# A change to a kernel

A Trainium2 kernel in Tile. Each change is traced through the code before it is run; then its result is given, and at the end why.

## The inputs

From the reference program:

~~~python
D_MODEL = 1024
BATCH = 1
SEQ = 256
DEPTH = 1
MEM_LEN = 256
POOL_WINDOWS = (2, 4, 8, 16)
POOL_GROUPS = 4
POOL_GROUP_DIM = D_MODEL // 8
POOL_DIM = POOL_GROUPS * POOL_GROUP_DIM
MLA_HEADS = 8
QK_NOPE_DIM = 128
QK_ROPE_DIM = 64
V_HEAD_DIM = 128
Q_LORA_RANK = 384
KV_LORA_RANK = 256
MLA_V_DIM = MLA_HEADS * V_HEAD_DIM
ROPE_THETA = 10000.0
Q_BLOCK = 128
XATTN_HEADS = 4
XATTN_HEAD_DIM = 128
XATTN_DIM = XATTN_HEADS * XATTN_HEAD_DIM
N_BRANCHES = 3
IN_SPLIT_SIZES = (POOL_DIM, Q_LORA_RANK, KV_LORA_RANK, QK_ROPE_DIM, XATTN_DIM, N_BRANCHES * D_MODEL)
D_IN = sum(IN_SPLIT_SIZES)
N_GROUPS = 4
EXPERTS_PER_GROUP = 8
N_EXPERTS = N_GROUPS * EXPERTS_PER_GROUP
TOP_K = 2
D_EXPERT = D_MODEL // 4
MOE_BLOCK = 128
RMS_EPS = 1e-6
NEG_INF = -1e30
N_HEADS = 16
HEAD_DIM = D_MODEL // N_HEADS
N_MIXERS = 2
CHUNK = 64
LEFT_CHUNKS = 8
BAND = (LEFT_CHUNKS + 1) * CHUNK
REL_CLIP = 128
N_REL = (CHUNK - 1) + REL_CLIP + 1
N_A_LAYERS = (DEPTH + N_MIXERS - 1) // N_MIXERS
def setup_inputs(seed=0):
    out = dict(first_inputs(seed))
    for name, value in second_inputs(seed + 1).items():
        if name != "x":
            out[name + "_2"] = value
    return out
def setup_inputs(seed=0):
    import zlib
    import numpy as np
    out = dict(_drawn_inputs(seed))
    spreads = {}
    factors = {'gate_b': 3.337,
     'mem_norm_g': 2.777,
     'b_router_group': 8.0,
     'b_router_expert': 2.71,
     'g_post_mix_2': 3.501,
     'g_pre_ffn_2': 3.595,
     'g_post_ffn_2': 4.84}
    for name, (base, spread) in spreads.items():
        noise = np.random.default_rng([zlib.crc32(name.encode()), seed]).standard_normal(out[name].shape)
        drawn = base * np.exp(spread * noise) if base else spread * noise
        out[name] = __import__('jax').numpy.asarray(drawn.astype(out[name].dtype))
    for name, factor in factors.items():
        out[name] = (out[name] * factor).astype(out[name].dtype)
    return out
~~~

## The kernel

This version passes the check below. Parts that the changes do not touch are left out, as marked.

~~~python
import math
from collections import deque
from contextlib import ExitStack
import numpy as np
import concourse.bass as bass
import concourse.tile as tile
from concourse import mybir
from concourse.bass import ds
from concourse._compat import with_exitstack
F32 = mybir.dt.float32
F32R = mybir.dt.float32r
BF = mybir.dt.bfloat16
I32 = mybir.dt.int32
AF = mybir.ActivationFunctionType
OP = mybir.AluOpType
AX = mybir.AxisListType.X
EPS = 1e-6
NEG = -1.0e30
CAP = 32
C_ID, C_IOTA, C_IOT0, C_INVF, C_MASK, C_LST, C_END = 0, 128, 160, 192, 224, 352, 480
GAINS = [("mix_norm_g", 1024), ("q_norm_g", 384), ("kv_norm_g", 256), ("mem_norm_g", 1024),
         ("ffn_norm_g", 1024), ("final_norm_g", 1024), ("g_pre_mix_2", 1024), ("g_post_mix_2", 1024),
         ("g_pre_ffn_2", 1024), ("g_post_ffn_2", 1024), ("b_router_group", 4), ("b_router_expert", 32)]
G_OFF = {}
_o = 0
for _n, _w in GAINS:
    G_OFF[_n] = (_o, _w)
    _o += _w
G_LEN = _o
def _chunk_list():
    r = np.arange
    c = [("kv", "w_in", 0, 8, r(896, 1152)), ("q0", "w_in", 0, 8, r(512, 768)),
         ("q1", "w_in", 0, 8, np.concatenate([r(768, 896), r(1152, 1216)])),
         ("uk", "w_uk", 0, 2, r(1024)), ("uv", "w_uv", 0, 2, r(1024)),
         ("uqr", "w_uq", 0, 3, np.concatenate([h * 192 + 128 + r(64) for h in range(8)])),
         ("uqn0", "w_uq", 0, 3, np.concatenate([h * 192 + r(128) for h in range(0, 4)])),
         ("uqn1", "w_uq", 0, 3, np.concatenate([h * 192 + r(128) for h in range(4, 8)])),
         ("mk0", "w_mem_kv", 0, 8, r(0, 256)), ("mk1", "w_mem_kv", 0, 8, r(256, 512)),
         ("xq0", "w_in", 0, 8, r(1216, 1472)), ("xq1", "w_in", 0, 8, r(1472, 1728)),
         ("u0", "w_in", 0, 8, r(0, 256)), ("u1", "w_in", 0, 8, r(256, 512)),
         ("mv0", "w_mem_kv", 0, 8, r(512, 768)), ("mv1", "w_mem_kv", 0, 8, r(768, 1024))]
    def gate(i, j):
        return [(f"ga{i}_{j}", "w_in", 0, 8, 1728 + i * 1024 + j * 256 + r(256))]
    c += gate(0, 0)
    for i, (n, src, kt) in enumerate((("brp", "w_br_pool", 4), ("brm", "w_br_mla", 8), ("brx", "w_br_mem", 4))):
        for j in range(4):
            if i < 2 or j < 3:
                c += gate(i + (j == 3), (j + 1) % 4)
            c += [(f"{n}{j}", src, 0, kt, j * 256 + r(256))]
            if i == 2 and j:
                c += [(f"wo{j - 1}", "w_out", (j - 1) * 256, 2, r(1024))]
    c += [("wo3", "w_out", 768, 2, r(1024))]
    b1 = len(c)
    def qkv(n, g):
        return [(f"b{n}{g}", "w_qkv_2", 0, 8, "qkv".index(n) * 1024 + g * 256 + r(256))]
    for g in range(4):
        c += qkv("k", g) + qkv("q", g) + qkv("v", g)
    for g in range(4):
        c += [(f"bo{g}", "w_o_2", g * 256, 2, r(1024))]
    for i in range(12):
        if i < 11:
            c += [(f"fg{i}", "w_gate_2", 0, 8, i * 256 + r(256)), (f"fu{i}", "w_up_2", 0, 8, i * 256 + r(256))]
        if i:
            c += [(f"fd{i - 1}", "w_down_2", (i - 1) * 256, 2, r(1024))]
    return c, b1
CHUNKS, N_B1 = _chunk_list()
C_OFF, _o = {}, 0
for _c in CHUNKS:
    _n, _w = _c[0], _c[3] * len(_c[4])
    if _n[:3] not in ("brp", "brx"):
        C_OFF[_n] = (_o, _w, 0, 1)
        _o += 128 * _w
    elif int(_n[3]) % 2 == 0:
        for _i in range(2):
            C_OFF[_n[:3] + str(int(_n[3]) + _i)] = (_o, _w, _i, 2)
        _o += 256 * _w
C_LEN = _o
def _constants():
    c = np.zeros((128, C_END), np.float32)
    i = np.arange(128)
    c[:, C_ID:C_ID + 128] = np.eye(128)
    c[:, C_MASK:C_MASK + 128] = np.where(i[None, :] <= i[:, None], 0.0, NEG)
    c[:, C_LST:C_LST + 128] = i[:, None] < i[None, :]
    c[:, C_IOTA:C_IOTA + 32] = np.arange(1, 33)
    c[:, C_IOT0:C_IOT0 + 32] = np.arange(32)
    c[:, C_INVF:C_INVF + 32] = (1.0 / (10000.0 ** (np.arange(0, 64, 2) / 64.0))).astype(np.float32)
    s = np.arange(256)
    pool = np.zeros((128, 4, 384), np.float32)
    for g, w in enumerate((2, 4, 8, 16)):
        d = s[None, :] - s[:, None]
        a = np.where((d >= 0) & (d < w), 1.0 / np.minimum(s + 1, w)[None, :], 0.0) - (d == 0)
        pool[:, g, :256] = a[:128]
        pool[:, g, 256:] = a[128:, 128:]
    return c, pool.reshape(128, 1536)
def layout(I):
    f = lambda n: np.ascontiguousarray(np.asarray(I[n]))
    W = {n: f(n)[0] for n in ("w_in", "w_uq", "w_uk", "w_uv", "w_mem_kv", "w_br_pool", "w_br_mla", "w_br_mem", "w_out",
                              "w_qkv_2", "w_o_2", "w_gate_2", "w_up_2", "w_down_2")}
    wd = np.empty(C_LEN, np.float32)
    for name, src, k0, kt, cols in CHUNKS:
        o, n, i, m = C_OFF[name]
        a = W[src][k0:k0 + kt * 128][:, cols].reshape(kt, 128, len(cols)).transpose(1, 0, 2)
        wd[o:o + 128 * n * m].reshape(128, m, n)[:, i] = a.reshape(128, n)
    turned = lambda n: np.ascontiguousarray(f(n)[0].reshape(256, 8, 128).transpose(2, 1, 0).reshape(128, 2048))
    c, pool = _constants()
    gb = f("gate_b")[0].reshape(3, 8, 128).transpose(2, 0, 1).reshape(128, 24)
    psc = f("pool_scale")[0].reshape(4, 128).T
    gmx, gme = (f(n)[0].reshape(8, 128).T for n in ("mix_norm_g", "mem_norm_g"))
    q, k = np.arange(128)[:, None], np.arange(128)[None, :]
    rb = f("rel_bias_2")[0]
    diag = rb[:, np.clip(q - k, -63, 128) + 63]
    diag = np.where((q < 64) & (k >= 64), np.float32(NEG), diag)
    off = rb[:, np.clip(q + 128 - k, -63, 128) + 63]
    bias = np.stack([off, diag], axis=2)
    return {
        "x": f("x")[0], "xT": turned("x"), "memT": turned("mem"),
        "pos": np.ascontiguousarray(f("positions")[0].reshape(2, 128).T),
        "wd": wd, "cst": c, "cpool": pool,
        "vecs": np.ascontiguousarray(np.concatenate([gb, psc, gmx, gme], axis=1)),
        "gains": np.concatenate([f(n).reshape(-1) for n, _ in GAINS]),
        "poolw": np.ascontiguousarray(f("pool_w")[0].transpose(1, 0, 2).reshape(128, 512)),
        "wr": np.ascontiguousarray(np.concatenate([f("w_router_group")[0], f("w_router_expert")[0]], axis=1).reshape(128, 288)),
        "bias": np.ascontiguousarray(bias.transpose(1, 0, 2, 3).reshape(128, 4096)),
        "weg": f("w_gate_e")[0], "weu": f("w_up_e")[0], "wed": f("w_down_e")[0],
    }
def body(ctx, tc, I, out, dbg=None, until=None, cfg=None):
    nc = tc.nc
    cfg = dict(dict(ia=0, ip=3, iw=(1, 3), io=2, s8=23, s4=2, s2=3, x1=2, s1=5, sm=16, la=2, la1=4, la2=2, la4=3, e2=2, e4=2, e5=4, laq=1, lq=(0, 1), lak=2, lav=2, warm=14, la3=(4, 5), dm=(17, 16, 12), d0=6, d1=3, d2=13, d3=14, at3=(1,0), db=14, d4=5, wide=2,
                    slow={"fg0", "fu0", "uqn1"}, native=set() | {f"eu{2 * i + 1}" for i in range(16)}), **(cfg or {}))
    dbg = dbg or {}
    SB = ctx.enter_context(tc.tile_pool(name="sb", bufs=1))
    PS = ctx.enter_context(tc.tile_pool(name="ps", bufs=8, space=bass.MemoryType.PSUM))
    ctx.enter_context(tc.manual_schedule())
    cnt = [0]
    def nm(s):
        cnt[0] += 1
        return f"{s}_{cnt[0]}"
    def slots(tag):
        def new(shape, dt=F32, name=tag):
            return SB.tile(shape, dt, tag=tag, bufs=cfg[tag], name=nm(name))
        return new
    s8, s4, s2, s1, sm = (slots(t) for t in ("s8", "s4", "s2", "s1", "sm"))
    def keep(shape, dt=F32, name="k"):
        n = nm(name)
        return SB.tile(shape, dt, tag=n, bufs=1, name=n)
    def bank(shape, dt=F32, name="ps"):
        return PS.tile(shape, dt, tag="ps", bufs=8, name=nm(name))
    def dump(name, t):
        if name in dbg:
            nc.gpsimd.dma_start(dbg[name], t)
    act, dve, pe, pool = nc.scalar, nc.vector, nc.tensor, nc.gpsimd
    def copy(eng, o, i):
        if eng is act:
            act.activation(o, i, AF.Copy)
        else:
            dve.tensor_copy(o, i)
    def split(hi, lo, src):
        act.activation(hi, src, AF.Copy)
        dve.tensor_sub(lo, src, hi.bitcast(F32))
    LAST = {f"ed{e}": None for e in range(28, 32)}
    bias = {}
    def load_bias(g, eng):
        bias[g] = s4([128, 4, 256], name="bias")
        eng.dma_start(bias[g].rearrange("p h k -> p (h k)"), I["bias"][:, 1024 * g:1024 * g + 1024])
    BY_K = {"kv", "q0", "q1", "mv0", "mv1", "u0", "u1", "bv0", "bv1", "bv2", "bv3", "fg0", "fu0"}
    class Stream:
        def __init__(self, items):
            self.items, self.raw, self.parts = items, {}, {}
            self.units, self.first = [], []
            for c, (n, ap, shape) in enumerate(items):
                self.first.append(len(self.units))
                whole = n[0] == "e" or n in cfg["native"] or int(np.prod(shape[1:])) <= 1024
                self.units += [(c, h, 1 if whole else 2) for h in range(1 if whole else 2)]
            self.nl = self.nu = self.i = 0
            self.depth, self.la, self.later = cfg["d0"], cfg["la"], None
        def load(self, pieces=1):
            n, ap, shape = self.items[self.nl]
            if self.nl in self.raw:
                self.nl += 1
                return
            t = s8([128, 2048], name="raw")
            w = ap.shape[1] // pieces
            if n in LAST:
                LAST[n] = [(v.rearrange("p (j n) -> p j n", j=2)) for v in (t, ap)]
                parts = [(n, 0, 512)] + [(m, c, 256) for c in (512, 768) for m in LAST if n == "ed31"]
                for m, c, w in parts:
                    o, i = LAST[m]
                    nc.sync.dma_start(o[:, :, c:c + w], i[:, :, c:c + w])
            else:
                for i in range(pieces):
                    nc.sync.dma_start(t[:, i * w:i * w + w], ap[:, i * w:i * w + w])
            self.raw[self.nl] = t
            if C_OFF.get(n, (0, 0, 0, 1))[3] == 2:
                self.raw[self.nl + 2] = t[:, w // 2:w]
            self.nl += 1
            if n in ("bq0", "bv0"):
                load_bias(int(n == "bv0"), nc.sync)
        def conv(self):
            c, h, nh = self.units[self.nu]
            n, ap, shape = self.items[c]
            if self.nl <= c:
                self.load()
            kt, w = shape[1], int(np.prod(shape[1:]))
            src = self.raw[c][:, :w].rearrange("p (k n) -> p k n", k=kt)
            if nh == 2:
                if n in BY_K:
                    src = src[:, h * kt // 2:(h + 1) * kt // 2]
                else:
                    src = src[:, :, h * (w // kt) // 2:(h + 1) * (w // kt) // 2]
            if n[0] == "e" or n in cfg["native"]:
                self.parts[self.nu] = (src,)
            else:
                kt, nw = src.shape[1:]
                t = s8([128, 2, 1024], F32R, name="hilo")
                hi, lo = (t[:, i, :kt * nw].rearrange("p (k n) -> p k n", k=kt) for i in range(2))
                act.activation(hi, src, AF.Copy)
                slow = n in cfg["slow"]
                if slow:
                    second = lambda: pool.tensor_tensor(out=lo, in0=src, in1=hi.bitcast(F32), op=OP.subtract)
                else:
                    second = lambda: dve.tensor_sub(lo, src, hi.bitcast(F32))
                if self.later is None or slow:
                    second()
                else:
                    self.later.append(second)
                self.parts[self.nu] = hi, lo
            if h == nh - 1:
                self.raw.pop(c)
            self.nu += 1
            while self.nl < min(c + 1 + self.depth, len(self.items)):
                self.load()
        def upto(self, n):
            while self.nu < min(n, len(self.units)):
                self.conv()
        def early(self, n):
            self.later = later = []
            self.upto(self.first[self.i + n])
            self.later = None
            return lambda: [f() for f in later]
        def halves(self, name):
            assert self.items[self.i][0] == name, (self.items[self.i][0], name)
            u = self.first[self.i]
            for h in range(self.units[u][2]):
                self.upto(u + h + 1 + self.la)
                yield self.parts.pop(u + h)
            self.i += 1
        def next(self, name):
            assert self.items[self.i][0] == name, (self.items[self.i][0], name)
            u = self.first[self.i]
            n = self.units[u][2]
            self.upto(u + n + self.la)
            self.i += 1
            return [self.parts.pop(u + h) for h in range(n)]
    def dense(cs):
        r = []
        for n, _, _, kt, cols in cs:
            o, w, i, m = C_OFF[n]
            r.append((n, I["wd"][o:o + 128 * w * m].rearrange("(p n) -> p n", p=128), (128, kt, len(cols))))
        return r
    def expert(n, e):
        j = 2 if n == "wed" else 8
        return [(f"e{n[2]}{e}", I[n][e].rearrange("(p j) f -> p (j f)", j=j), (128, j, 2048 // j))]
    items = dense(CHUNKS[:N_B1])
    for q in range(8):
        for n in ("weg", "weu", "wed"):
            for e in range(4 * q, 4 * q + 4):
                items += expert(n, e)
    items += dense(CHUNKS[N_B1:])
    W = Stream(items)
    def wide_row(name, t, eng):
        o, w = G_OFF[name]
        eng.dma_start(t, bass.AP(tensor=I["gains"].tensor, offset=I["gains"].offset + o, ap=[[0, 128], [1, w]]))
    def gain(name, eng=pool, t=None):
        t = s4([128, G_OFF[name][1]], name="g") if t is None else t
        wide_row(name, t, eng)
        return t
    def rsqrt(m, r=None):
        n = m.shape[-1]
        t, y = sm([128, n]), sm([128, n])
        r = sm([128, n]) if r is None else r
        dve.tensor_scalar(r.bitcast(I32), m.bitcast(I32), -0.5, 0x5F3759DF, op0=OP.mult, op1=OP.add)
        dve.tensor_mul(t, r, r)
        dve.tensor_mul(y, t, m)
        dve.scalar_tensor_tensor(y, y, -10.0 / 3, y, op0=OP.add, op1=OP.mult)
        dve.scalar_tensor_tensor(r, y, 5.0, r, op0=OP.add, op1=OP.mult)
        dve.tensor_mul(t, r, r)
        dve.scalar_tensor_tensor(t, t, -27.0 / 1024, m, op0=OP.mult, op1=OP.mult)
        dve.scalar_tensor_tensor(r, t, 0.5625, r, op0=OP.add, op1=OP.mult)
        return r
    def rstd(ss, d):
        m = sm([128, ss.shape[-1]])
        dve.tensor_scalar(m, ss, 1.0 / d, EPS, op0=OP.mult, op1=OP.add)
        return rsqrt(m)
    def square_sum(src, acc):
        w = src.shape[-1]
        j = s2([128, 1024], BF, name="junk")
        act.activation(j[:, :w], src, AF.Square, accum_out=acc)
    def transposed(src, tt, b, hi, lo, whole=None):
        take_turned(turn(src, b), tt, b, hi, lo, whole)
    def turn(src, b):
        p = bank([128, 4, 128])
        for k in range(4):
            pe.transpose(p[:, k], src[:, (4 * b + k) * 128:(4 * b + k + 1) * 128], ident)
        return p
    def take_turned(p, tt, b, hi, lo, whole=None):
        o = [t[:, 4 * b:4 * b + 4, tt * 128:tt * 128 + 128] for t in (hi, lo, whole) if t is not None]
        if whole is not None:
            copy(act, o[2], p)
            p = o[2]
        split(o[0], o[1], p)
    def pieces(w, n0, n, kt):
        if w[0][0].shape[1] == kt:
            width = w[0][0].shape[2]
            c = slice(n0 % width, n0 % width + n)
            return [tuple(t[:, :, c] for t in w[n0 // width]) + (0,)]
        return [tuple(t[:, :, n0:n0 + n] for t in p) + (i * p[0].shape[1],) for i, p in enumerate(w)]
    def mm_tok(o, x, w, tt, n0=0, first=True, last=True, part="hl"):
        kt = x[0].shape[1]
        xs = slice(tt * 128, tt * 128 + 128)
        ps = pieces(w, n0, o.shape[-1], kt)
        if "h" in part:
            for hi, lo, k0 in ps:
                for k in range(hi.shape[1]):
                    pe.matmul(o, x[0][:, k0 + k, xs], hi[:, k], start=first and k0 + k == 0, stop=False)
                    pe.matmul(o, x[1][:, k0 + k, xs], hi[:, k], start=False, stop=False)
        if "l" in part:
            for hi, lo, k0 in ps:
                for k in range(hi.shape[1]):
                    pe.matmul(o, x[0][:, k0 + k, xs], lo[:, k], start=False, stop=last and k0 + k == kt - 1)
    def mm_col(o, x, w, b):
        kt = x[0].shape[1]
        (hi, lo, _), = pieces(w, b * 128, 128, kt)
        for k in range(kt):
            pe.matmul(o, hi[:, k], x[0][:, k], start=k == 0, stop=False)
            pe.matmul(o, hi[:, k], x[1][:, k], start=False, stop=False)
        for k in range(kt):
            pe.matmul(o, lo[:, k], x[0][:, k], start=False, stop=k == kt - 1)
    def col_chunk(name, x):
        p = bank([128, 2, 256])
        b = 0
        for w in W.halves(name):
            for i in range(w[0].shape[2] // 128):
                mm_col(p[:, b], x, [w], i)
                b += 1
        return p
    def tok_chunk(name, x):
        w = W.next(name)
        p = bank([128, 2, w[0][0].shape[2]])
        for tt in range(2):
            mm_tok(p[:, tt], x, w, tt)
        return p
    def accumulators():
        return [[bank([128, 512], name="acc") for _ in range(2)] for _ in range(2)]
    def k_part(w, acc, x, tt, first, last):
        for n in range(2):
            mm_tok(acc[tt][n], x, w, tt, n * 512, first, last)
    def k_chunk(name, acc, x, first, last):
        for n, w in enumerate(W.halves(name)):
            for tt in range(2):
                mm_tok(acc[tt][n], x, [w], tt, 0, first, last)
    cst, tri = keep([128, C_MASK], name="cst"), s1([128, 2, 128], name="tri")
    vecs = keep([128, 44], name="vecs")
# ... lines 363 to 372 left out
    for tt in range(2):
# ... lines 374 to 389 left out
    def row_factors(r, eng=act):
        p = bank([128, 256])
        for tt in range(2):
            pe.matmul(p[:, tt * 128:tt * 128 + 128], r[:, tt:tt + 1].to_broadcast([128, 128]), ident, start=True, stop=True)
        t = s1([128, 256], name="rows")
        copy(eng, t, p)
        return t
# ... lines 397 to 405 left out
    hT = s8([128, 8, 256], F32R, name="hT"), s8([128, 8, 256], F32R, name="hT")
    W.la = 0
    def x_parts(k0):
        for k in range(k0, k0 + 4):
            g = vecs[:, 28 + k:29 + k]
            act.activation(hT[0][:, k], xr[:, k], AF.Copy, scale=g)
            dve.scalar_tensor_tensor(hT[1][:, k], xr[:, k], g, hT[0][:, k].bitcast(F32), op0=OP.mult, op1=OP.subtract)
    x_parts(0)
    w = W.next("kv")
    x_parts(4)
    for i, (hi, lo) in enumerate(w):
# ... lines 417 to 427 left out
    MAGIC, PI = 12582912.0, 3.1415925
    for tt in range(2):
# ... lines 430 to 450 left out
    ssl, ssq = sm([128, 2]), sm([128, 2, 2])
    w = W.next("q0")
    for tt in range(2):
        square_sum(X[:, tt], ss[:, tt:tt + 1])
    for tt in range(2):
        square_sum(p_kv[tt], ssl[:, tt:tt + 1])
    dve.tensor_scalar(mx, ss, 1.0 / 1024, EPS, op0=OP.mult, op1=OP.add)
    W.la = cfg["la"]
    def latent_rstd(ss, d):
        dve.tensor_scalar(ss, ss, 1.0 / d, None, op0=OP.mult)
        dve.scalar_tensor_tensor(ss, mx, EPS, ss, op0=OP.mult, op1=OP.add)
        return rsqrt(ss)
    rl = latent_rstd(ssl, 256)
    ckv, cq = s2([128, 2, 256], name="ckv"), s4([128, 2, 384], name="cq")
    for tt in range(2):
# ... lines 466 to 468 left out
        for tt in range(2):
# ... lines 470 to 473 left out
    def latent(src, k0, kn, dst):
        p = bank([128, 2, 256])
        for k in range(kn):
            for tt in range(2):
                pe.transpose(p[:, k, tt * 128:tt * 128 + 128], src[:, tt, (k0 + k) * 128:(k0 + k + 1) * 128], ident)
        split(dst[0][:, k0:k0 + kn], dst[1][:, k0:k0 + kn], p[:, :kn])
    W.la = cfg["laq"]
    w = W.next("q1")
    p_q1 = [bank([128, 192]) for _ in range(2)]
    for part in "hl":
        for tt in range(2):
            mm_tok(p_q1[tt], hT, w, tt, part=part)
        if part == "h":
            latent(ckv, 0, 2, ckvT)
            W.upto(W.first[W.i] + 4)
            W.la = cfg["lak"]
    for tt in range(2):
        square_sum(p_q0[tt], ssq[:, 0, tt:tt + 1])
# ... lines 492 to 494 left out
    for tt in range(2):
# ... lines 496 to 499 left out
    knT = s8([128, 8, 256], name="knT")
    w = W.next("uk")
    for b in range(4):
        p = bank([128, 2, 256])
# ... lines 504 to 506 left out
    V = s8([128, 2, 1024], name="v")
    W.la = cfg["lav"]
    w = W.next("uv")
    W.la = cfg["la1"]
    for tt in range(2):
        for n in range(2):
# ... lines 513 to 515 left out
            if (tt, n) == cfg["lq"]:
                for k0, kn in ((0, 2), (2, 1)):
                    latent(cq, k0, kn, cqT)
                W.upto(W.first[W.i] + 4)
    rx_rows = row_factors(rx)
    hb = keep([128, 24], name="hb")
    act.activation(hb, vecs[:, :24], AF.Copy, scale=0.5)
    KVM = s8([128, 2, 1024], name="kvm")
    kmT = KVM[:, 0].rearrange("p (a b) -> p a b", a=4)
    VM = KVM[:, 1].rearrange("p (a b) -> p a b", a=2)
    def memk(i, p):
        dve.tensor_mul(kmT[:, 2 * i:2 * i + 2], p, rm_rows[:, None, :].to_broadcast([128, 2, 256]))
    def memv(i):
        p = tok_chunk(f"mv{i}", memT)
        for tt in range(2):
            act.activation(VM[:, tt, 256 * i:256 * i + 256], p[:, tt], AF.Copy, scale=rm[:, tt:tt + 1])
    def rope(o, src, tt, nh):
        t = s2([128, 8, 64], name="rt")[:, :nh]
        dve.tensor_mul(o, src, cc[:, tt, None, :].to_broadcast([128, nh, 64]))
        dve.tensor_mul(t[:, :, 0:32], src[:, :, 32:64], sn[:, tt, None, 0:32].to_broadcast([128, nh, 32]))
        dve.tensor_mul(t[:, :, 32:64], src[:, :, 0:32], sn[:, tt, None, 32:64].to_broadcast([128, nh, 32]))
        dve.tensor_add(o, o, t)
# ... lines 538 to 553 left out
    for tt in range(2):
# ... lines 555 to 557 left out
    QR = s8([128, 2, 1024], name="qr")
    qr = QR[:, 0].rearrange("p (a b c) -> p a b c", a=2, b=8)
    qrT = QR[:, 1].rearrange("p (a b) -> p a b", a=4)
    w = W.next("uqr")
    for tt in range(2):
        p = bank([128, 8, 64])
# ... lines 564 to 571 left out
    W.depth = cfg["d1"]
    qnT = s8([128, 8, 256], name="qnT")
    def uqn(g):
        w = W.next(f"uqn{g}")
        for b in range(2):
            p = bank([128, 2, 256])
            for i in range(2):
                mm_col(p[:, i], cqT, w, 2 * b + i)
            copy(act, qnT[:, 4 * g + 2 * b:4 * g + 2 * b + 2], p)
# ... lines 581 to 584 left out
    for tt in range(2):
# ... lines 586 to 601 left out
    def soft_max(s, nh, scale, src=None):
        src = s if src is None else src
        mx, nx, su, rc = sm([128, 4]), sm([128, 4]), sm([128, 4]), sm([128, 4])
        dve.tensor_reduce(mx[:, :nh], src, axis=AX, op=OP.max)
        dve.tensor_scalar(nx[:, :nh], mx[:, :nh], -scale, None, op0=OP.mult)
        for h in range(nh):
            act.activation(s[:, h], src[:, h], AF.Exp, bias=nx[:, h:h + 1], scale=scale, accum_out=su[:, h:h + 1])
        return s, nh, su, rc
    def soft_div(s, nh, su, rc):
        dve.reciprocal(rc[:, :nh], su[:, :nh])
        for h in range(nh):
            dve.tensor_scalar(s[:, h], s[:, h], rc[:, h:h + 1], None, op0=OP.mult)
    class Heads:
        def __init__(self, g, pairs, score, mask_fn, scale, value, take):
            self.g, self.pairs, self.score, self.mask_fn = g, pairs, score, mask_fn
            self.scale, self.value, self.take = scale, value, take
            self.at = {h: (i, j) for i, hs in enumerate(pairs) for j, h in enumerate(hs)}
        def scores(self):
            self.p1 = [bank([128, 2, 256]) for _ in self.pairs]
            self.p0 = [bank([128, 2, 128]) for _ in self.pairs]
            for p, qt, n in ((self.p1, 1, 256), (self.p0, 0, 128)):
                for j in range(2):
                    for i, hs in enumerate(self.pairs):
                        self.score(p[i][:, j], 4 * self.g + hs[j], qt, n)
            t = s8([128, 3, 512], name="s")
            self.s1 = [t[:, i].rearrange("p (a b) -> p a b", a=2) for i in range(2)]
            self.s0 = t[:, 2].rearrange("p (a b) -> p a b", a=4)
        def soft(self):
            self.st = []
            for i in range(2):
                self.mask_fn(self.s1[i], self.p1[i], [4 * self.g + h for h in self.pairs[i]], 1)
                self.st.append(soft_max(self.s1[i], 2, self.scale))
            for k, hs in enumerate(self.pairs):
                self.mask_fn(self.s0[:, 2 * k:2 * k + 2], self.p0[k], [4 * self.g + h for h in hs], 0)
            self.st.append(soft_max(self.s0, 4, self.scale))
        def div(self):
            for st in self.st:
                soft_div(*st)
        def turn(self):
            self.pt = s8([128, 4, 384], name="pT")
            for h in range(4):
                b, j = self.at[h]
                pt = bank([128, 384])
                pe.transpose(pt[:, 128:256], self.s1[b][:, j, 0:128], ident)
                pe.transpose(pt[:, 256:384], self.s1[b][:, j, 128:256], ident)
                pe.transpose(pt[:, 0:128], self.s0[:, 2 * b + j], ident)
                copy(act if h % 2 else dve, self.pt[:, h], pt)
        def outputs(self):
            for i in range(2):
                po = bank([128, 2, 256])
                for h in (2 * i, 2 * i + 1):
                    self.value(po, 4 * self.g + h, self.pt[:, h])
                self.take(2 * self.g + i, po)
    def score_mla(o, h, qt, n):
        qs = slice(qt * 128, qt * 128 + 128)
        pe.matmul(o, qnT[:, h, qs], knT[:, h, 0:n], start=True, stop=False)
        pe.matmul(o, qrT[:, h // 2, qs], krT[:, h % 2, 0:n], start=False, stop=True)
    def mask_mla(s, p, hs, qt):
        if qt:
            copy(act, s[:, :, 0:128], p[:, :, 0:128])
        k = slice(128 * qt, 128 * qt + 128)
        dve.tensor_add(s[:, :, k], p[:, :, k], mask[:, None, :].to_broadcast([128, 2, 128]))
    def value_mla(po, h, pt):
        o = po[:, h % 2]
        vs = slice(h * 128, h * 128 + 128)
        pe.matmul(o, V[:, 0, vs], pt[:, 0:256], start=True, stop=False)
        pe.matmul(o[:, 128:256], V[:, 1, vs], pt[:, 256:384], start=False, stop=True)
    def take_mla(i, po):
        split(yT["mla"][0][:, 2 * i:2 * i + 2], yT["mla"][1][:, 2 * i:2 * i + 2], po)
    yT = {"mla": tuple(s8([128, 8, 256], F32R, name="mla") for _ in range(2))}
    XU = s8([128, 2, 1024], name="xu")
    xqT = XU[:, 0].rearrange("p (a b) -> p a b", a=4)
    u = XU[:, 1].rearrange("p (a b) -> p a b", a=2)
    def xq(i):
        dve.tensor_mul(xqT[:, 2 * i:2 * i + 2], col_chunk(f"xq{i}", hT), rx_rows[:, None, :].to_broadcast([128, 2, 256]))
    def up(i):
        p = tok_chunk(f"u{i}", hT)
        for tt in range(2):
            act.activation(u[:, tt, 256 * i:256 * i + 256], p[:, tt], AF.Copy, scale=rx[:, tt:tt + 1])
    gate = {}
    def gates(i, j):
        p = col_chunk(f"ga{i}_{j}", hT)
        gate[i, j] = t = s2([128, 2, 256], name="gate")
        dve.tensor_mul(t, p, rx_rows[:, None, :].to_broadcast([128, 2, 256]))
        for b in range(2):
            c = i * 8 + 2 * j + b
            act.activation(t[:, b], t[:, b], AF.Tanh, bias=hb[:, c:c + 1], scale=0.5)
    merged, mh = [], {}
    def branch(i, j):
        if not merged:
            merged.append(s8([128, 8, 256], name="merged"))
        m, g = merged[0][:, 2 * j:2 * j + 2], gate.pop((i, j))
        p = col_chunk("br" + "pmx"[i] + str(j), yT[("pool", "mla", "mem")[i]])
# ... lines 695 to 704 left out
    A = [Heads(g, ((0, 1), (2, 3)), score_mla, mask_mla, 192 ** -0.5, value_mla, take_mla) for g in range(2)]
# ... lines 706 to 708 left out
    xq(1)
    A[0].div()
    up(0)
    A[0].turn()
# ... lines 713 to 731 left out
    memv(1)
    A[1].div()
    gates(0, 0)
    A[1].turn()
    sx = s8([128, 4, 2, 256], name="sx")
    st = []
    for i in range(2):
        for qt in range(2):
            p = bank([128, 2, 256])
            for h in range(2):
                pe.matmul(p[:, h], xqT[:, 2 * i + h, qt * 128:qt * 128 + 128], kmT[:, 2 * i + h], start=True, stop=True)
            st.append(soft_max(sx[:, 2 * i + qt], 2, 128 ** -0.5, p))
    for b in range(2):
        p = bank([128, 2, 256])
# ... lines 746 to 760 left out
    for h in range(4):
# ... lines 762 to 765 left out
        copy(act if h % 2 else dve, tx[:, h], p)
    W.depth, W.la = cfg["d2"], cfg["la2"]
    gates(0, 2)
    for i in range(2):
# ... lines 770 to 786 left out
    BIG = 3.0e38
    L = keep([128, 2, 40], name="L")
# ... lines 789 to 793 left out
    for i in range(3):
        for j in range(4):
            if (i, j) == cfg["at3"]:
                W.depth = cfg["d3"]
            if i or j:
                if j < 3 and (i, j) > (0, 1):
                    gates(i, j + 1)
# ... lines 801 to 812 left out
    H = s8([128, 2, 1024], name="h2")
    ssx = sm([128, 2, 2])
    XG = [s4([128, 8, 128], name="xg") for _ in range(2)]
# ... lines 816 to 818 left out
    def seed(tt, n):
        acc2.append(bank([128, 512], name="acc"))
        pe.matmul(acc2[-1], ident, X1[:, tt, n * 512:n * 512 + 512], start=True, stop=False)
    def x1(tt, n):
        s = slice(n * 512, n * 512 + 512)
        dve.tensor_add(X1[:, tt, s], X1[:, tt, s], acc[tt][n])
        square_sum(X1[:, tt, s], ssx[:, tt, n:n + 1])
    def turn_x1(tt, b):
        p = bank([128, 4, 128])
        for k in range(4):
            pe.transpose(p[:, k], xj[tt][:, 4 * b + k], ident)
        return p
    w, h = W.next("wo3"), mh.pop(3)
    k_part(w, acc, h, 0, False, True)
    mm_tok(acc[1][0], h, w, 1, 0, False, True)
# ... lines 834 to 851 left out
    for tt in range(2):
# ... lines 853 to 857 left out
    for tt in range(2):
        act.activation(H[:, tt], X1[:, tt], AF.Copy, scale=r[:, tt:tt + 1])
    for tt in range(2):
# ... lines 861 to 866 left out
    for tt in range(2):
        dve.max(mg[:, tt], L[:, tt, 0:8])
    dve.tensor_copy(rpg[:, :, 0:1], mg[:, :, 0:1])
    for tt in range(2):
        dve.match_replace(eg[:, tt], rpg[:, tt], L[:, tt, 0:8], BIG)
    dve.tensor_scalar(pen, eg[:, :, 0:4], 0.5 * BIG, NEG, op0=OP.is_lt, op1=OP.mult)
    for tt in range(2):
        dve.tensor_add(em[:, tt].rearrange("p (g e) -> p g e", g=4), L[:, tt, 8:40].rearrange("p (g e) -> p g e", g=4),
                       pen[:, tt, :, None].to_broadcast([128, 4, 8]))
    for tt in range(2):
        dve.max(me[:, tt], em[:, tt])
    dve.tensor_copy(rpe[:, :, 0:2], me[:, :, 0:2])
    for tt in range(2):
        dve.match_replace(er[:, tt], rpe[:, tt], em[:, tt], BIG)
    M = keep([128, 2, 32], BF, name="M")
# ... lines 882 to 892 left out
    OH = {}
    def onehot(q):
        t = s1([128, 2, 4, 32], name="oh")
        for tt in range(2):
            dve.tensor_tensor(out=t[:, tt], in0=rk[:, tt, 4 * q:4 * q + 4, None].to_broadcast([128, 4, 32]),
                              in1=iota1[:, None, :].to_broadcast([128, 4, 32]), op=OP.is_equal)
        OH[q] = t
    onehot(0)
    def gather(q):
        hj = [H[:, tt].rearrange("p (q j) -> p j q", j=8) for tt in range(2)]
        for b in range(2):
            p = bank([128, 4, 128], name="gat")
            for k in range(4):
                for tt in range(2):
                    pe.matmul(p[:, k], hj[tt][:, 4 * b + k], OH[q][:, tt].rearrange("p e s -> p (e s)"), start=tt == 0, stop=tt == 1)
            if b:
                dve.tensor_mul(XG[q % 2][:, 4:8], p, gcol[:, 4:8, None].to_broadcast([128, 4, 128]))
            else:
                for k in range(4):
                    act.activation(XG[q % 2][:, k], p[:, k], AF.Copy, scale=gcol[:, k:k + 1])
# ... lines 913 to 917 left out
    for tt in range(2):
# ... lines 919 to 925 left out
    for tt in range(2):
# ... lines 927 to 937 left out
        for tt in range(2):
# ... lines 939 to 964 left out
    def guard():
        rv = nc.values_load(mosti[0:1, 0:1], min_val=0, max_val=256)
        with tc.If(rv > CAP):
            overflow()
    W.la, W.depth = 0, cfg["dm"][0]
    W.upto(W.first[W.i] + 1)
    gather(0)
    PT, G = {}, {}
    def combine_weights(q):
        p = bank([128, 256], name="ptp")
        o = OH.pop(q)
        for tt in range(2):
            t = s1([128, 4, 32], name="ohw")
            pool.tensor_tensor(out=t, in0=o[:, tt], in1=Wt[:, tt, 4 * q:4 * q + 4, None].to_broadcast([128, 4, 32]),
                               op=OP.mult)
            pe.transpose(p[:, tt * 128:tt * 128 + 128], t.rearrange("p e s -> p (e s)"), ident)
        PT[q] = s1([128, 256], name="pt")
        copy(act, PT[q], p)
    def gate_up(q, n, width):
        if n == "g":
            G[q] = bank([128, 2, 256], name="gu")
        for e0 in range(0, 4, width):
            w = {e: W.next(f"e{n}{4 * q + e}")[0][0] for e in range(e0, e0 + width)}
            for k in range(8):
                for e in w:
                    s = slice(32 * e, 32 * e + 32)
                    pe.matmul(G[q][s, int(n == "u")], XG[q % 2][:, k, s], w[e][:, k], start=k == 0, stop=k == 7)
    def act_mul(q):
        g = G.pop(q)
        sl, a = s1([128, 256], name="silu"), s1([128, 2, 128], name="act")
        act.activation(sl, g[:, 0], AF.Silu)
        dve.tensor_mul(a, sl.rearrange("p (q j) -> p j q", j=2), g[:, 1].rearrange("p (q j) -> p j q", j=2))
        return a
    def act_T(q, a):
        t = bank([128, 2, 128], name="aT")
        for j in range(2):
            pe.transpose(t[:, j], a[:, j], ident)
        G[q] = s1([128, 2, 128], name="at")
        copy(act, G[q], t)
    def down(q, w, y, c=0, n=512):
        for j in range(2):
            for e in w:
                s = slice(32 * e, 32 * e + 32)
                pe.matmul(y[s, :n], G[q][:, j, s], w[e][:, j, c:c + n], start=j == 0, stop=j == 1)
    def take_down(q, y, eng, c=0, n=512):
        copy(eng, Y[:, q % 2, c:c + n], y[:, :n])
    def combine(q, c=0, n=512, tts=(0, 1)):
        for tt in tts:
            pe.matmul(acc[tt][c // 512][:, c % 512:c % 512 + n], PT[q][:, tt * 128:tt * 128 + 128], Y[:, q % 2, c:c + n],
                      start=False, stop=q == 7 and (c + n) % 512 == 0)
    for q in range(8):
        W.depth = cfg["dm"][min(q, len(cfg["dm"]) - 1)]
        width = 4 if q < cfg["wide"] else 2
        gate_up(q, "g", width)
        if q < 7:
            onehot(q + 1)
        if q == 0:
            guard()
        combine_weights(q)
        gate_up(q, "u", width)
        if q == 5:
            GG = s8([128, 2, 1024], name="gg")
            g_fp, g_fin = GG[:, 0], GG[:, 1]
            for t, n in ((g_fp, "g_pre_mix_2"), (g_fin, "final_norm_g")):
                pool.dma_start(t[0:1], I["gains"][None, G_OFF[n][0]:G_OFF[n][0] + 1024])
        if q == 7:
            W.depth = cfg["d4"]
        a = act_mul(q)
        if q:
            combine(q - 1)
        act_T(q, a)
        if q == 6:
            for n in (512, 0):
                s = slice(n, n + 512)
                p = [bank([128, 512]) for _ in range(2)]
                for i in range(2):
                    pe.matmul(p[i], ident[0:1, 0:1].to_broadcast([1, 128]), GG[0:1, i, s], start=True, stop=True)
                act.activation(g_fin[:, s], p[1], AF.Copy)
                dve.tensor_mul(g_fp[:, s], p[0], g_fin[:, s])
        if q < 7:
            gather(q + 1)
        if q:
            combine(q - 1, 512)
        else:
            Y = s8([128, 2, 1024], name="Y")
        y = [bank([128, 512], name="y") for _ in range(2)]
        if q == 7:
            width = 4
        for e0 in range(0, 4, width):
            w = {e: W.next(f"ed{4 * q + e}")[0][0] for e in range(e0, e0 + width)}
            down(q, w, y[0])
            if q < 7:
                down(q, w, y[1], 512)
        take_down(q, y[0], act)
        if q < 7:
            take_down(q, y[1], dve, 512)
    XF, XP = s8([128, 2, 1024], name="x2g"), s8([128, 2, 1024], name="x2gg")
    sa, sb = sm([128, 2, 2]), sm([128, 2, 2])
    hT = s8([128, 8, 256], F32R, name="hT"), s8([128, 8, 256], F32R, name="hT")
    def xp(tt, n):
        s = slice(n * 512, n * 512 + 512)
        dve.tensor_mul(XP[:, tt, s], acc[tt][n], g_fp[:, s])
    combine(7)
    for tt in range(2):
        xp(tt, 0)
        square_sum(acc[tt][0], sa[:, tt, 0:1])
    down(7, w, y[1], 512, 256)
    take_down(7, y[1], dve, 512, 256)
    pt = [turn(XP[:, 0], 0)]
    y = bank([128, 256], name="y")
    down(7, w, y, 768, 256)
    take_down(7, y, dve, 768, 256)
    pt.append(turn(XP[:, 1], 0))
    hl = [[t[:, 4 * b:4 * b + 4, tt * 128:tt * 128 + 128] for t in hT] for b in range(2) for tt in range(2)]
    for tt in range(2):
        act.activation(hl[tt][0], pt[tt], AF.Copy)
    second_k = W.early(1)
    combine(7, 512, 256)
    for tt in range(2):
        combine(7, 768, 256, (tt,))
        xp(tt, 1)
    pt += [turn(XP[:, tt], 1) for tt in range(2)]
    for tt in range(2):
        dve.tensor_sub(hl[tt][1], pt[tt], hl[tt][0].bitcast(F32))
    for i in range(2, 4):
        split(*hl[i], pt[i])
    for tt in range(2):
        square_sum(acc[tt][1], sa[:, tt, 1:2])
    if "x2" in dbg:
        for tt in range(2):
            for n in range(2):
                t = s2([128, 512], name="dbg")
                copy(act, t, acc[tt][n])
                nc.gpsimd.dma_start(dbg["x2"][:, tt, n * 512:n * 512 + 512], t)
    if until == "x2":
        return
    second_k()
    W.la = cfg["la4"]
    second = W.early(cfg["e2"])
    second()
    for tt in range(2):
        for n in range(2):
            s = slice(n * 512, n * 512 + 512)
            dve.tensor_mul(XF[:, tt, s], acc[tt][n], g_fin[:, s])
            square_sum(XF[:, tt, s], sb[:, tt, n:n + 1])
    def factors_2():
        s, m = sm([128, 2, 2]), sm([128, 2, 2])
        dve.tensor_add(s[:, 0], sa[:, :, 0], sa[:, :, 1])
        dve.tensor_add(s[:, 1], sb[:, :, 0], sb[:, :, 1])
        dve.tensor_scalar(m[:, 0], s[:, 0], 1.0 / 1024, EPS, op0=OP.mult, op1=OP.add)
        dve.tensor_scalar(m[:, 1], s[:, 1], 1.0 / 1024, None, op0=OP.mult)
        dve.scalar_tensor_tensor(m[:, 1], m[:, 0], EPS, m[:, 1], op0=OP.mult, op1=OP.add)
        r = rsqrt(m.rearrange("p a b -> p (a b)"), keep([128, 4], name="r2"))
        r8 = keep([128, 2], name="r8")
        dve.tensor_scalar(r8, r[:, 2:4], 0.125, None, op0=OP.mult)
        return r[:, 0:2], r[:, 2:4], r8
    oT = s8([128, 8, 256], F32R, name="oT"), s8([128, 8, 256], F32R, name="oT")
    KQV = {}
    def proj(n, g):
        if n == "k":
            KQV[g] = s8([128, 3, 2, 256], name="kqv")
        return tok_chunk(f"bv{g}", hT) if n == "v" else col_chunk(f"b{n}{g}", hT)
    def take(n, g, p):
        o = KQV[g][:, "kqv".index(n)]
        if n == "k":
            dve.tensor_mul(o, p, r12_rows[:, None, :].to_broadcast([128, 2, 256]))
        elif n == "q":
            copy(act, o, p)
        else:
            for tt in range(2):
                act.activation(o[:, tt], p[:, tt], AF.Copy, scale=r12[:, tt:tt + 1])
    def score_2(o, h, qt, n):
        b = 64 * (h % 2)
        t, i = KQV[h // 4], (h % 4) // 2
        pe.matmul(o, t[b:b + 64, 1, i, qt * 128:qt * 128 + 128], t[b:b + 64, 0, i, 0:n], start=True, stop=True)
    def mask_2(s, p, hs, qt):
        for i, h in enumerate(hs):
            dve.scalar_tensor_tensor(s[:, i], p[:, i], r8[:, qt:qt + 1], bias[h // 4][:, h % 4, 128 - 128 * qt:256],
                                     op0=OP.mult, op1=OP.add)
    def value_2(po, h, pt):
        b = 64 * (h % 2)
        v = KQV[h // 4][:, 2]
        vs = slice((h % 4) * 64, (h % 4) * 64 + 64)
        o = po[b:b + 64, 0]
        pe.matmul(o, v[:, 0, vs], pt[:, 0:256], start=True, stop=False)
        pe.matmul(o[:, 128:256], v[:, 1, vs], pt[:, 256:384], start=False, stop=True)
    def take_2(i, po):
        split(oT[0][:, i], oT[1][:, i], po[:, 0])
    def wo2(g, tt, w):
        k_part(w, acc2, tuple(t[:, 2 * g:2 * g + 2] for t in oT), tt, g == 0, g == 3)
    A = [Heads(g, ((0, 2), (1, 3)), score_2, mask_2, 1.0, value_2, take_2) for g in range(4)]
    second = W.early(1 + cfg["e2"])
    p = {"k": proj("k", 0)}
    r1, r12, r8 = factors_2()
    second()
    second = W.early(1 + cfg["e2"])
    p["q"] = proj("q", 0)
    r12_rows = row_factors(r12)
    for n in "kq":
        take(n, 0, p[n])
    second()
    take("v", 0, proj("v", 0))
    X3 = XF
    for tt in range(2):
        act.activation(X3[:, tt], XF[:, tt], AF.Copy, scale=r1[:, tt:tt + 1])
    dump("x3", X3)
    for g in range(3):
        A[g].scores()
        A[g].soft()
        if g < 2:
            load_bias(g + 2, act)
        take("k", g + 1, proj("k", g + 1))
        take("q", g + 1, proj("q", g + 1))
        A[g].div()
        take("v", g + 1, proj("v", g + 1))
        A[g].turn()
        A[g].outputs()
    A[3].scores()
    A[3].soft()
    GG = s8([128, 2, 1024], name="gg")
    g_po, g_pf = gain("g_post_mix_2", t=GG[:, 0]), gain("g_pre_ffn_2", t=GG[:, 1])
    acc2 = accumulators()
    for g in range(2):
        w = W.next(f"bo{g}")
        for tt in range(2):
            wo2(g, tt, w)
    A[3].div()
    w = [W.next("bo2")]
    wo2(2, 0, w[0])
    A[3].turn()
    A[3].outputs()
    w.append(W.next("bo3"))
    def square_sums(acc, n, ss=None):
        ss = sm([128, 2]) if ss is None else ss
        square_sum(acc[n], ss[:, n:n + 1])
        return ss
    def post_rstd(ss, eps, r):
        m = sm([128, 1])
        dve.scalar_tensor_tensor(m, ss[:, 0:1], 1.0 / 1024, eps, op0=OP.mult, op1=OP.add)
        dve.scalar_tensor_tensor(m, ss[:, 1:2], 1.0 / 1024, m, op0=OP.mult, op1=OP.add)
        return rsqrt(m, r)
    XP, X4 = s8([128, 2, 1024], name="x4g"), s8([128, 2, 1024], name="x4")
    hT = s8([128, 8, 256], F32R, name="hT"), s8([128, 8, 256], F32R, name="hT")
    r, ss4, m4, r4 = keep([128, 2]), sm([128, 2, 2]), keep([128, 2]), keep([128, 2])
    def x4_mul(tt, n):
        s = slice(n * 512, n * 512 + 512)
        dve.tensor_mul(X4[:, tt, s], acc2[tt][n], g_po[:, s])
    def x4(tt, ss):
        post_rstd(ss, eps1, r[:, tt:tt + 1])
        for n in range(2):
            s = slice(n * 512, n * 512 + 512)
            dve.scalar_tensor_tensor(X4[:, tt, s], X4[:, tt, s], r[:, tt:tt + 1], X3[:, tt, s], op0=OP.mult, op1=OP.add)
            dve.tensor_mul(XP[:, tt, s], X4[:, tt, s], g_pf[:, s])
    def x4_rstd(tt):
        m = m4[:, tt:tt + 1]
        for n in range(2):
            square_sum(X4[:, tt, n * 512:n * 512 + 512], ss4[:, tt, n:n + 1])
        dve.scalar_tensor_tensor(m, ss4[:, tt, 0:1], 1.0 / 1024, eps1, op0=OP.mult, op1=OP.add)
        dve.scalar_tensor_tensor(m, ss4[:, tt, 1:2], 1.0 / 1024, m, op0=OP.mult, op1=OP.add)
        rsqrt(m, r4[:, tt:tt + 1])
    wo2(3, 0, w[1])
    ss = square_sums(acc2[0], 1, square_sums(acc2[0], 0))
    for n in range(2):
        x4_mul(0, n)
    x4(0, ss)
    wo2(2, 1, w[0])
    wo2(3, 1, w[1])
    pt = [turn(XP[:, 0], b) for b in range(2)]
    ss = square_sums(acc2[1], 0)
    for b in range(2):
        x4_mul(1, b)
        take_turned(pt[b], 0, b, *hT)
    x4(1, square_sums(acc2[1], 1, ss))
    second = W.early(cfg["e5"])
    w = [W.next("fg0"), W.next("fu0")]
    pg, pu = bank([128, 2, 256]), bank([128, 2, 256])
    mm_tok(pg[:, 0], hT, w[0], 0)
    mm_tok(pu[:, 0], hT, w[1], 0)
    for b in range(2):
        transposed(XP[:, 1], 1, b, *hT)
    x4_rstd(0)
    mm_tok(pg[:, 1], hT, w[0], 1)
    x4_rstd(1)
    second()
    mm_tok(pu[:, 1], hT, w[1], 1)
    dump("x4", X4)
    g_pf2 = gain("g_post_ffn_2")
    FA = {}
    for i in range(12):
        if i < 11:
            if i % 2 == 0:
                fa = s8([128, 2, 2, 2, 256], F32R, name="fa")
            f = fa[:, i % 2]
            FA[i] = f[:, 0], f[:, 1]
            sg = s2([128, 2, 256], name="sg")
            if i == 0:
                for tt in range(2):
                    act.activation(sg[:, tt], pg[:, tt], AF.Silu, scale=r4[:, tt:tt + 1])
                dve.tensor_mul(sg, sg, pu)
            else:
                pg = col_chunk(f"fg{i}", hT)
                if i == 1:
                    r4_rows = row_factors(r4)
                dve.tensor_mul(sg, pg, r4_rows[:, None, :].to_broadcast([128, 2, 256]))
                act.activation(sg, sg, AF.Silu)
                if i == 1:
                    p = bank([128, 2, 256])
                    for b in range(2):
                        for tt in range(2):
                            pe.transpose(p[:, b, tt * 128:tt * 128 + 128], sg0[:, tt, b * 128:b * 128 + 128], ident)
                    split(*FA[0], p)
                pu = col_chunk(f"fu{i}", hT)
                dve.tensor_mul(sg, sg, pu)
                split(f[:, 0], f[:, 1], sg)
            sg0 = sg
        if i == 0:
            acc3 = accumulators()
        elif i < 10:
            k_chunk(f"fd{i - 1}", acc3, FA.pop(i - 1), i == 1, False)
    O = s8([128, 2, 1024], name="o")
    w = [W.next(f"fd{i}") for i in (9, 10)]
    dve.tensor_scalar(m4, m4, EPS, None, op0=OP.mult)
    for tt in range(2):
        for i in range(2):
            k_part(w[i], acc3, FA[9 + i], tt, False, i == 1)
        ss = square_sums(acc3[tt], 1, square_sums(acc3[tt], 0))
        for n in range(2):
            s = slice(n * 512, n * 512 + 512)
            if (tt, n) == (1, 1):
                act.activation(O[:, tt, s], acc3[tt][n], AF.Copy)
                pool.tensor_tensor(out=O[:, tt, s], in0=O[:, tt, s], in1=g_pf2[:, s], op=OP.mult)
            else:
                dve.tensor_mul(O[:, tt, s], acc3[tt][n], g_pf2[:, s])
        post_rstd(ss, m4[:, tt:tt + 1], r[:, tt:tt + 1])
        for n in range(2):
            s = slice(n * 512, n * 512 + 512)
            dve.scalar_tensor_tensor(O[:, tt, s], O[:, tt, s], r[:, tt:tt + 1], X4[:, tt, s], op0=OP.mult, op1=OP.add)
            nc.sync.dma_start(out[tt * 128:tt * 128 + 128, s], O[:, tt, s])
def kernel(**inputs):
    import concourse.bacc as _bacc
    from concourse.bass_utils import run_bass_kernel_spmd as _run
    arrays = layout(inputs)
    nc = _bacc.Bacc("TRN2", target_bir_lowering=False, num_devices=1)
    I = {n: nc.dram_tensor(f"in_{n}_dram", a.shape, mybir.dt.from_np(a.dtype), kind="ExternalInput").ap()
         for n, a in arrays.items()}
    out = nc.dram_tensor("out_0_dram", (256, 1024), F32, kind="ExternalOutput").ap()
    with tile.TileContext(nc) as tc:
        with ExitStack() as ctx:
            body(ctx, tc, I, out)
    r = _run(nc, [{f"in_{n}_dram": a for n, a in arrays.items()}], core_ids=[0])
    return np.asarray(r.results[0]["out_0_dram"]).reshape(1, 256, 1024)
~~~

## The check

Each version is built for the chip and then run in the instruction-level simulator with its race detector on. The run must end, and the outputs must be finite and agree with the reference within bounds. A version can fail by a data race, a semaphore race, a deadlock, NaN or inf, wrong values, a read of memory that it has not written, or a refusal by the build. The simulator fills memory that was never written with NaN and refuses most reads of bytes that still belong to an earlier tile. Tile gives a tile its slot at its first write; tiles of one tag take their slots in the order in which the code first writes them, while other ready work may be reordered; a deadlock over slots is found when the kernel is built. The race detector takes semaphore waits and drains, with what follows from them, as order. Queue order serves between TensorE's matmuls and transposes, except in the row-tile case below; on another engine it does not order a compute instruction's write after an earlier compute instruction's read, whatever the distance. It also counts as data races, when nothing orders them, two engines on one PSUM bank and 32-partition quadrant, reads included; two matmuls from different row tiles of one tiling mode into one bank and quadrant; and two Pool instructions in which different Q7 cores both read or both write the same 16 partitions, the cores being counted from each operand's start partition. A wait on an engine's compute instruction covers its earlier compute instructions. Most reads of SBUF or PSUM bytes last written under another tensor's name are refused, padding included.

## Change 1, to the kernel above

~~~diff
--- before.py
+++ after.py
@@ -126,7 +126,7 @@
 def body(ctx, tc, I, out, dbg=None, until=None, cfg=None):
     nc = tc.nc
     cfg = dict(dict(ia=0, ip=3, iw=(1, 3), io=2, s8=23, s4=2, s2=3, x1=2, s1=5, sm=16, la=2, la1=4, la2=2, la4=3, e2=2, e4=2, e5=4, laq=1, lq=(0, 1), lak=2, lav=2, warm=14, la3=(4, 5), dm=(17, 16, 12), d0=6, d1=3, d2=13, d3=14, at3=(1,0), db=14, d4=5, wide=2,
-                    slow={"fg0", "fu0", "uqn1"}, native=set() | {f"eu{2 * i + 1}" for i in range(16)}), **(cfg or {}))
+                    slow={"uqn1"}, native=set() | {f"eu{2 * i + 1}" for i in range(16)}), **(cfg or {}))
     dbg = dbg or {}
     SB = ctx.enter_context(tc.tile_pool(name="sb", bufs=1))
     PS = ctx.enter_context(tc.tile_pool(name="ps", bufs=8, space=bass.MemoryType.PSUM))
@@ -1181,19 +1181,19 @@
         A[g].outputs()
     A[3].scores()
     A[3].soft()
+    A[3].div()
     GG = s8([128, 2, 1024], name="gg")
     g_po, g_pf = gain("g_post_mix_2", t=GG[:, 0]), gain("g_pre_ffn_2", t=GG[:, 1])
     acc2 = accumulators()
-    for g in range(2):
-        w = W.next(f"bo{g}")
-        for tt in range(2):
-            wo2(g, tt, w)
-    A[3].div()
-    w = [W.next("bo2")]
-    wo2(2, 0, w[0])
+    w = {0: W.next("bo0")}
+    for tt in range(2):
+        wo2(0, tt, w[0])
+    for g in (1, 2):
+        w[g] = W.next(f"bo{g}")
+        wo2(g, 0, w[g])
     A[3].turn()
     A[3].outputs()
-    w.append(W.next("bo3"))
+    w[3] = W.next("bo3")
     def square_sums(acc, n, ss=None):
         ss = sm([128, 2]) if ss is None else ss
         square_sum(acc[n], ss[:, n:n + 1])
@@ -1222,13 +1222,13 @@
         dve.scalar_tensor_tensor(m, ss4[:, tt, 0:1], 1.0 / 1024, eps1, op0=OP.mult, op1=OP.add)
         dve.scalar_tensor_tensor(m, ss4[:, tt, 1:2], 1.0 / 1024, m, op0=OP.mult, op1=OP.add)
         rsqrt(m, r4[:, tt:tt + 1])
-    wo2(3, 0, w[1])
+    wo2(3, 0, w[3])
     ss = square_sums(acc2[0], 1, square_sums(acc2[0], 0))
     for n in range(2):
         x4_mul(0, n)
     x4(0, ss)
-    wo2(2, 1, w[0])
-    wo2(3, 1, w[1])
+    for g in (1, 2, 3):
+        wo2(g, 1, w[g])
     pt = [turn(XP[:, 0], b) for b in range(2)]
     ss = square_sums(acc2[1], 0)
     for b in range(2):
~~~

### Trace

1. Hunks in order.
 - `slow={"uqn1"}`: `fg0` and `fu0` leave the set. In `Stream.conv` this changes the engine and the time of the `lo` write into tag `s8`, tile `hilo`.
 - `A[3].div()` moves in front of `GG` and `acc2`. It touches the `s` tile of head group 3 and `sm` reciprocals.
 - The `bo0`, `bo1`, `bo2` calls are regrouped: `wo2(0, 0)`, `wo2(0, 1)`, `wo2(1, 0)`, `wo2(2, 0)`. `w` becomes a dict. The hilo tiles of `bo1` and `bo2` live longer, and the four `acc2` banks are touched.
 - `w[3] = W.next("bo3")` replaces the append.
 - `wo2(3, 0, w[3])`: only the name changes.
 - `for g in (1, 2, 3): wo2(g, 1, w[g])` replaces the calls for 2 and 3.

2. Accumulation over `acc2`. `wo2` passes `first = g == 0` and `last = g == 3`. Row tile 0 gets g = 0, 1, 2, 3. Row tile 1 gets g = 0 early, then 1, 2, 3. Each of the four accumulators is its own bank with one start. The Trainium skill's PSUM page says that `first_mm` clears a bank's bits for the quadrants written; no other start touches these banks in between, so no partial sum is lost. The operands are `oT[:, 2g:2g+2]`. For g = 1 and 2 they were written by `A[1].outputs()` and `A[2].outputs()`; for g = 3, `A[3].outputs()` precedes `wo2(3, 0)`. This closes.

3. PSUM slots. `A[3].scores()` takes four banks, and `soft()` reads them for the last time. `acc2` takes four, leaving four for the `pt` and `po` banks of `turn` and `outputs`. Then `turn(XP[:, 0], b)` uses two, and `pg` and `pu` two. The tag has eight, and the number live at once is unchanged.

4. Is `div` safe earlier? `soft_div` reads `su`, which the Exp activations in `soft` wrote through `accum_out`, and it scales `s` in place before `turn` reads it. The new position still follows `soft()` and precedes `turn()`. This closes.

5. Do the longer lives of `bo1` and `bo2` close an `s8` cycle over 23 slots? Each `bo` chunk is 2 * 1024 = 2048 elements, hence two units, each with one hilo tile. `W.la` is `la4` = 3 and `W.depth` is `d4` = 5.
 - At `W.next("bo2")` the units reach `fg0` half 0. Live hilo: bo1 2, bo2 2, bo3 2, fg0 1 = 7. Raw: `fg0` plus five ahead = 6. Others: `X3` 1, `oT` 2, `GG` 1, `KQV[3]` 1, `s` 1 = 6. Together 19, with `pT` 20.
 - At `W.next("bo3")` after `outputs`: hilo 6 + 3 = 9, raw 6, `X3`, `oT`, `GG` 4: 19. `X4` and `XP` make 21.
 - The new `hT` pair is first written by `take_turned`, after the `wo2(g, 1)` matmuls, which need nothing newer and free six hilo tiles and `oT`.
 - After `W.early(4)`: hilo 8, raw 5, `X3`, `XP`, `X4`, `GG`, `hT` 6 = 19.
 No cycle appears.

6. Names. `w[1]`, `w[2]`, `w[3]` are dict keys that exist before `wo2(g, 1, w[g])`. Later `w = [W.next("fg0"), W.next("fu0")]` rebinds it. The loop variable `g` is passed as an argument. This closes.

7. The `slow` change. In `conv`:
 `if self.later is None or slow: second()` / `else: self.later.append(second)`.
 Before, `fg0` and `fu0` were slow, so `lo` was written at once by Pool in every case. Now `second` is `dve.tensor_sub(lo, src, hi.bitcast(F32))`, an operand form that other chunks use with SBUF sources of one shape. It is immediate only while `self.later` is None. Which units of `fg0` and `fu0` are converted inside an `early` call?

8. Unit walk. `fg0` and `fu0` are (128, 8, 256), 2048 elements, not native, so two units each. Call the first unit of `bo3` U: bo3 is U, U+1; fg0 is U+2, U+3; fu0 is U+4, U+5; fg1 is U+6, U+7; fu1 is U+8, U+9.
 - `W.next("bo2")` has u = U-2, so `upto(U-2+2+3)` = `upto(U+3)`: the last unit is U+2, fg0 half 0, `later` None, written at once.
 - `W.next("bo3")`: `upto(U+5)`: units U+3 and U+4 are converted, fg0 half 1 and fu0 half 0, again at once. Unit U+5, fu0 half 1, is not.
 - `second = W.early(cfg["e5"])` with e5 = 4: `self.i` now stands at `fg0`, so `upto(self.first[self.i + 4])` runs to the first unit of `fd0`, U+10. It converts U+5 to U+9 with `self.later = later`.
 So for fu0 half 1, `act.activation(hi, src, AF.Copy)` is emitted and its `lo` subtraction is only put in the list.

9. Is `lo` read before `second()`? The sequence printed is `w = [W.next("fg0"), W.next("fu0")]`, then `mm_tok(pg[:, 0], hT, w[0], 0)`, `mm_tok(pu[:, 0], hT, w[1], 0)`, the transposes, `x4_rstd(0)`, `mm_tok(pg[:, 1], ...)`, `x4_rstd(1)`, and only then `second()`.
 The two `next` calls convert nothing more, since `nu` is U+10 already and their targets are U+7 and U+9.
 `fu0` is in `BY_K`, so its halves are k 0..3 and k 4..7, `w[0][0].shape[1]` is 4 against kt = 8, and `pieces` returns both parts. With the default `part="hl"`, the last loop issues `pe.matmul(o, x[0][:, k0 + k, xs], lo[:, k], ...)` for k0 = 0 and k0 = 4. At k0 = 4 this reads `t[:, 1, :1024]` of the U+5 tile.
 That region has no writer yet in program order. Tile waits only on recorded writes; the recorded one is the `hi` activation into `t[:, 0]`. The deferred subtraction comes later in the program and is ordered after this read.

10. What do those bytes hold? The `s8` slots have been reused since the start of the kernel, so the second half of the slot carries an earlier tile's bytes, such as a weight or an attention tile. The new tile took the slot through its `hi` write, which covers only the first 4 KiB per partition. The check refuses a matmul's read of bytes that belong to an earlier tile. `pg[:, 0]` is unaffected, because both units of `fg0` had `lo` written at once. `fg1` and `fu1` are also deferred, but they are read after `second()`.

11. Pool side: removing the `fg0` and `fu0` subtractions leaves only the gain DMAs on Pool there, and no wait of theirs hung on those subtractions.

12. Weighing. The bank, slot and accumulation changes close by counting. The `slow` change fails on every schedule: the first row tile of the `fu0` projection multiplies by a `lo` half that no instruction has written. The forecast is a refused read of another tile's data in `mm_tok(pu[:, 0], hT, w[1], 0)`; wrong values would be only the milder form of the same fault. Parts left out do not bear on this, since the stream position is fixed by the printed `next` calls.

Verdict before the run: it reads memory that it has not written, or goes out of bounds (chance of passing: 3 in 100).

### Result

The version read memory that it had not written, or went out of bounds.

~~~text
RuntimeError: Attempt to read data for sbuf tensor hilo_852_6020 (id: 619) accessed memory that's potentially conflicting with
  - hilo_779_5631 (line 140, 
~~~

## Trying a fix

Steps 8 to 10 found it: `hilo_852_6020` is the `fu0` half-1 tile, whose deferred `lo` is read first; `hilo_779_5631` is the earlier owner of those bytes. Line 140 is the `SB.tile` call; the message is cut there. Only U+5 needs converting before `W.early`.

~~~diff
--- before.py
+++ after.py
@@ -1236,4 +1236,5 @@
         take_turned(pt[b], 0, b, *hT)
     x4(1, square_sums(acc2[1], 1, ss))
+    W.upto(W.first[W.i] + 4)
     second = W.early(cfg["e5"])
     w = [W.next("fg0"), W.next("fu0")]
~~~

`W.i` stands at `fg0`, so the added call runs to U+6 and writes both parts of U+5 while `later` is None. `early` then defers only U+6 to U+9, read after `second()`. Tile and load order stay the same, so the 23 `s8` slots see no new demand. The longer lives of `bo1` and `bo2` are the remaining risk, since the refused read may have hidden a race or a numeric fault, but the counts leave room. Chance of passing: 88 in 100.

The patched version passed the check.

The run confirms that converting the second `fu0` half before `W.early` closes the fault, and that the regrouped `acc2` calls and slot lives pass with it; the patched version was not run on a chip. It is a cure: the writer now stands before its reader. Only the deferral of that one half is given up; `fg1` and `fu1` stay deferred. The same call directly after `w[3] = W.next("bo3")` would also put this writer before its reader. The text before the run names longer lives of `bo1` and `bo2`; only those of `bo1` are extended over new code, because `bo2` was already held until `wo2(2, 1, w[0])`, at the place where the new loop stands.

## Why change 1 failed

The rule that decides is program order: a wait is made for a write recorded before the read, and the check refuses most reads of bytes that still belong to an earlier tile, this matmul's among them. Before the change, membership in `slow` protected this half, since its subtraction was emitted at once even inside `early`. A chip would be harmed too (not run): the matmul multiplies by stale bytes, because their writer is emitted later.

The trace in hindsight. The forecast was right, and steps 8 and 9 decided it. Recounting gives the same units and, in step 5, the same slot totals of 19, 20, 21 and 19. Step 10 left the older tile open, "such as a weight or an attention tile"; the message shows another `hilo` tile. The failing build reached simulation, which settles the slot-cycle doubt of step 5. That run stopped at the read; the pass of the patched version, whose accumulation calls are unchanged, bears out step 2. Steps 1 and 5 are wrong to say that the tiles of `bo2` live longer: before the change `wo2(2, 1, w[0])` already read them after `x4(0, ss)`, and now only the matmuls of `wo2(1, 1)` come in front of that read. The totals of step 5 do not change by this. No deciding step rested on left-out lines.

To carry over. When a chunk loses the path that writes its low half immediately, count which of its units are converted inside a deferring call such as `early`, and check that every read of each such unit's `lo` comes after the call that runs the deferred list.
